# A change to a kernel

A Trainium2 kernel in Tile. Each change is traced through the code before it is run; then its result is given, and at the end why.

## The inputs

From the reference program:

~~~python
D_MODEL = 1024
BATCH = 1
SEQ = 512
DEPTH = 2
CTX_LEN = 256
GRID_W = 64
A_WIDTH = 512
A_GROUPS = 4
CHUNK = 128
B_HEADS = 8
B_QK_DIM = 64
B_V_DIM = 2 * B_QK_DIM
B_WIDTH = B_HEADS * B_V_DIM
QK_COLS = 2 * B_HEADS * B_QK_DIM
Q_BLOCK = 128
ROPE_THETA = 10000.0
C_WIDTH = 512
CONV_W = 3
N_BRANCH = 3
D_FF = 2816
EPS = 1e-6
A_U = 0
A_V = A_U + A_WIDTH
B_Q = A_V + A_WIDTH
B_K = B_Q + QK_COLS
B_V = B_K + QK_COLS
C_IN = B_V + B_WIDTH
GATE = C_IN + 3 * C_WIDTH
IN_COLS = GATE + N_BRANCH * D_MODEL
kernel_name = 'hybrid_sgu_diffattn_shortconv_dit'
_drawn_inputs = setup_inputs
def setup_inputs(seed: int = 0) -> dict:
    key = jax.random.key(seed)
    ks = jax.random.split(key, 32)
    D = D_MODEL
    def nrm(k, shape, scale):
        return jax.random.normal(k, shape, jnp.float32) * scale
    return {
        'x': nrm(ks[0], (BATCH, SEQ, D), 1.0),
        'c': nrm(ks[1], (BATCH, D), 1.0),
        'ctx': nrm(ks[2], (BATCH, CTX_LEN, D), 1.0),
        'c_ctx': nrm(ks[3], (D,), 1.0),
        'ada_w': nrm(ks[4], (DEPTH, D, 6 * D), 0.5 * D ** -0.5),
        'ada_b': nrm(ks[5], (DEPTH, 6 * D), 0.02),
        'norm1_g': 1.0 + nrm(ks[6], (DEPTH, D), 0.02),
        'norm2_g': 1.0 + nrm(ks[7], (DEPTH, D), 0.02),
        'w_in': nrm(ks[8], (DEPTH, D, IN_COLS), D ** -0.5),
        'sgu_ln_g': 1.0 + nrm(ks[9], (DEPTH, A_WIDTH), 0.02),
        'sgu_w': nrm(ks[10], (DEPTH, A_GROUPS, CHUNK, CHUNK), CHUNK ** -0.5),
        'sgu_b': 1.0 + nrm(ks[11], (DEPTH, A_GROUPS, CHUNK), 0.02),
        'q_norm_g': 1.0 + nrm(ks[12], (DEPTH, B_QK_DIM), 0.02),
        'k_norm_g': 1.0 + nrm(ks[13], (DEPTH, B_QK_DIM), 0.02),
        'lam_q1': nrm(ks[14], (DEPTH, B_QK_DIM), 0.1),
        'lam_k1': nrm(ks[15], (DEPTH, B_QK_DIM), 0.1),
        'lam_q2': nrm(ks[16], (DEPTH, B_QK_DIM), 0.1),
        'lam_k2': nrm(ks[17], (DEPTH, B_QK_DIM), 0.1),
        'subln_g': 1.0 + nrm(ks[18], (DEPTH, B_V_DIM), 0.02),
        'conv_w': nrm(ks[19], (DEPTH, CONV_W, C_WIDTH), CONV_W ** -0.5),
        'w_br_a': nrm(ks[20], (DEPTH, A_WIDTH, D), A_WIDTH ** -0.5),
        'w_br_b': nrm(ks[21], (DEPTH, B_WIDTH, D), B_WIDTH ** -0.5),
        'w_br_c': nrm(ks[22], (DEPTH, C_WIDTH, D), C_WIDTH ** -0.5),
        'w_out': nrm(ks[23], (DEPTH, D, D), D ** -0.5),
        'ffn_up': nrm(ks[24], (DEPTH, D, 2 * D_FF), D ** -0.5),
        'ffn_conv_w': nrm(ks[25], (DEPTH, CONV_W, 2 * D_FF), CONV_W ** -0.5),
        'ffn_conv_b': nrm(ks[26], (DEPTH, 2 * D_FF), 0.02),
        'ffn_down': nrm(ks[27], (DEPTH, D_FF, D), D_FF ** -0.5),
    }
def setup_inputs(seed=0):
    import zlib
    import numpy as np
    out = dict(_drawn_inputs(seed))
    spreads = {}
    factors = {'norm1_g': 4.613,
     'norm2_g': 17.838,
     'sgu_ln_g': 50.845,
     'sgu_b': 50.054,
     'q_norm_g': 32.15,
     'k_norm_g': 27.687,
     'lam_q1': 3.558,
     'lam_k1': 11.266,
     'lam_q2': 3.613,
     'lam_k2': 4.852,
     'subln_g': 200.0,
     'ffn_conv_b': 21.031}
    for name, (base, spread) in spreads.items():
        noise = np.random.default_rng([zlib.crc32(name.encode()), seed]).standard_normal(out[name].shape)
        drawn = base * np.exp(spread * noise) if base else spread * noise
        out[name] = __import__('jax').numpy.asarray(drawn.astype(out[name].dtype))
    for name, factor in factors.items():
        out[name] = (out[name] * factor).astype(out[name].dtype)
    return out
~~~

## The kernel

This version passes the check below. Parts that the changes do not touch are left out, as marked.

~~~python
import math
from contextlib import ExitStack
from itertools import islice
import numpy as np
import concourse.bass as bass
import concourse.tile as tile
from concourse import mybir
from concourse.masks import make_identity
F32 = mybir.dt.float32
F32R = mybir.dt.float32r
I32 = mybir.dt.int32
AF = mybir.ActivationFunctionType
ALU = mybir.AluOpType
AX = mybir.AxisListType
PSUM = bass.MemoryType.PSUM
DRAM = bass.MemoryType.DRAM
NL, NC, T, D = 512, 256, 768, 1024
# ... lines 18 to 29 left out
N_VS = 2
def weave(*gens):
    act = [[g, 0.0, float(tot)] for g, tot in gens]
    while act:
        act.sort(key=lambda e: e[1] / e[2])
        e = act[0]
        try:
            e[1] += next(e[0])
        except StopIteration:
            act.remove(e)
# ... lines 40 to 44 left out
        self.keys, self.loaded, self.split = [], 0, 0
# ... lines 46 to 50 left out
            t = self.pool.tile([128, 1024], F32, tag="wraw", bufs=self.rbufs, name="wraw")
# ... lines 52 to 78 left out
        self.nc, self.dram, self.pool, self.bufs, self.limit = nc, dram, pool, bufs, 0
# ... lines 80 to 89 left out
        self.pool, self.bufs = pool, bufs
# ... lines 91 to 97 left out
class Net:
# ... lines 99 to 102 left out
    def rsqrt(self, pool, v, n, tag):
        y = pool.tile([128, n], F32, tag=tag + "y", bufs=1, name="rsy")
        t = pool.tile([128, n], F32, tag=tag + "t", bufs=1, name="rst")
        nv = pool.tile([128, n], F32, tag=tag + "n", bufs=1, name="rsn")
        self.rsqrt_in(y, v, t, nv)
        return y
    def rsqrt_in(self, y, v, t, nv):
        nc = self.nc
        nc.vector.tensor_scalar(y.bitcast(I32), v.bitcast(I32), 1, None, ALU.logical_shift_right)
        nc.vector.tensor_scalar(y.bitcast(I32), y.bitcast(I32), -1, 0x5F3759DF, ALU.mult, ALU.add)
        nc.vector.tensor_scalar(nv, v, -0.5, None, ALU.mult)
        for _ in range(3):
            nc.vector.tensor_tensor(t, y, y, ALU.mult)
            nc.vector.tensor_tensor(t, t, nv, ALU.mult)
            nc.vector.scalar_tensor_tensor(y, t, 1.5, y, ALU.add, ALU.mult)
    def split(self, hi, lo, x):
        self.nc.scalar.copy(hi, x)
        self.nc.vector.tensor_tensor(lo, x, hi.bitcast(F32), ALU.subtract)
    def gemm(self, w, ks, xs, segs, pss, c0=0, first=True, last=True):
# ... lines 122 to 135 left out
        segs = segs or self.segs
        w = w or self.ws.take(*key)
        pss = [self.mm.tile([128, 512], F32, tag="mm", name="mm") for _ in segs]
# ... lines 139 to 151 left out
    def ada_pe(self, l, n):
        nc = self.nc
        ps = self.ad.tile([128, 512], F32, tag="ad", name="ad")
# ... lines 155 to 166 left out
        def fin():
            pt = self.ad.tile([128, 512], F32, tag="ad", name="ad")
# ... lines 169 to 173 left out
    def ada_dve(self, l, n):
# ... lines 175 to 177 left out
        for q in range(8):
# ... lines 179 to 181 left out
            for s in range(ns):
                sc = self.silu[:, q, s:s + 1]
# ... lines 184 to 190 left out
        def fin():
            pt = self.ad.tile([128, 512], F32, tag="ad", name="ad")
            for s in range(ns):
                for i in range(4):
                    nc.tensor.matmul(pt[:, 4 * s + i:4 * s + i + 1], lhsT=acc[s][:, i * 128:(i + 1) * 128],
                                     rhs=self.ones[:, 0:1], start=True, stop=True)
            self.ada_fin([pt[:, 4 * s:4 * s + 4] for s in range(ns)], l, n)
        yield fin
    def ada_chunks(self, f, lst):
        pend = None
        for l, n in lst:
            for i, r in enumerate(f(l, n)):
                if pend and i == 1:
                    pend()
                    pend = None
                if callable(r):
                    pend = r
                else:
                    yield r
        if pend:
            pend()
        yield 500
# ... lines 213 to 217 left out
    def scales_set(self, sc, l, which, c0=0, c1=8):
        g = (PC_N1, PC_N2)[which]
        for s, (a, _) in enumerate(sc):
            self.nc.vector.scalar_tensor_tensor(a[:, c0:c1], self.mod[l][s][:, 24 * which + 8 + c0:24 * which + 8 + c1],
                                                1.0, self.pc[l][:, g + c0:g + c1], ALU.add, ALU.mult)
    def sq_acc(self, pool, k, x, o, m):
# ... lines 224 to 228 left out
        else:
            s = pool.tile([128, T], F32, tag="nsq", bufs=2, name="nsq")
            nc.scalar.activation(s[:, o:o + m], x, AF.Square)
            nc.vector.tensor_tensor(self.acc[:, o:o + m], self.acc[:, o:o + m], s[:, o:o + m], ALU.add)
    def norm_stat(self, o, m):
        nc = self.nc
        nb = m // 128
        ps = self.ad.tile([128, 512], F32, tag="ad", name="st")
        for b in range(nb):
            nc.tensor.matmul(ps[:, b:b + 1], lhsT=self.acc[:, o + b * 128:o + (b + 1) * 128],
                             rhs=self.ones[:, 0:1], start=True, stop=True)
        v = self.small.tile([128, nb], F32, tag=f"nv{nb}", bufs=2, name="nv")
        nc.vector.tensor_scalar(v, ps[:, 0:nb], 1.0 / D, EPS, ALU.mult, ALU.add)
        return self.rsqrt(self.small, v, nb, f"n{nb}")
    def norm_rows(self, dst, r, m):
        nc = self.nc
        ps = self.ad.tile([128, 512], F32, tag="ad", name="st")
        for b in range(m // 128):
            nc.tensor.matmul(ps[:, b * 128:(b + 1) * 128], lhsT=r[:, b:b + 1].to_broadcast([128, 128]),
                             rhs=self.ident, start=True, stop=True)
        nc.scalar.copy(dst, ps[:, :m])
    def norm_h(self):
        self.h = []
        for k in range(8):
            hh = self.slots.tile([128, T], F32R, tag=f"H{2 * k}", name="hh")
            hl = self.slots.tile([128, T], F32R, tag=f"H{2 * k + 1}", name="hl")
            self.h.append((hh, hl))
    def norm_apply(self, tmp, sc, xs, rb, seg, cut=8):
        nc = self.nc
        o, m, s = seg
        a, b = sc[s]
        def scaled(k):
            t = tmp()[:, :m]
            nc.vector.scalar_tensor_tensor(t, xs[k], a[:, k:k + 1], rb, ALU.mult, ALU.mult)
            return t
        t = None
        for k in range(8):
# ... lines 266 to 269 left out
            nc.vector.scalar_tensor_tensor(hl, t, b[:, k:k + 1], hh.bitcast(F32), ALU.add, ALU.subtract)
            t = t1
            yield
    def halves(self, pkeys, segs, evac):
        ws, pss = [], []
        def step(k, part, which=None):
            o = part[0]
            for i, key in enumerate(pkeys):
# ... lines 278 to 283 left out
                if len(pss[i]) == j:
                    pss[i].append(self.mm.tile([128, 512], F32, tag="mm", name="mm"))
# ... lines 286 to 297 left out
    def startup(self, xp, xt, load_x, pkeys, evac):
# ... lines 299 to 304 left out
        ada = self.ada_chunks(self.ada_pe, [(0, 0), (0, 2)])
        for k in range(8):
            next(ada)
            if len(xt) < 8:
                load_x()
            next(ada)
            for o, m, _ in (pa, pb):
# ... lines 312 to 316 left out
        for _ in ada:
            pass
        self.ws.split_to(2)
        sc = self.scales(0, 0)
        self.scales_set(sc, 0, 0, 0, 4)
# ... lines 322 to 328 left out
        ga, gb = (self.norm_apply(tmp, sc, [x[:, o:o + m] for x in xt], rb[:, o:o + m], (o, m, s), 4)
                  for o, m, s in (pa, pb))
        g1 = self.ada_chunks(self.ada_dve, [(0, 1)])
        g3 = self.ada_chunks(self.ada_pe, [(0, 3)])
        next(ga)
        for k in range(4):
            for _ in range(2):
                next(g1)
                next(g3)
            if k < 3:
                next(ga)
# ... lines 340 to 342 left out
        next(g3)
        for k in range(4):
            next(gb)
        for q in (g1, g3):
            for _ in q:
                pass
        self.scales_set(sc, 0, 0, 4, 8)
        next(ga)
        for k in range(4):
            step(k, pb)
        for k in range(4, 8):
            step(k, pa)
            next(ga if k < 7 else gb)
        for k in range(4, 8):
            if k > 4:
                next(gb)
# ... lines 359 to 364 left out
    def boundary(self, pool, l, which, xt, pkeys, segs, evac, tail, xb=None, tmpb=None):
        parts = self.parts()
        (ao, am, _), (bo, bm, _) = parts
        sc = self.scales(l, which)
        self.scales_set(sc, l, which)
# ... lines 370 to 379 left out
        for i, w in enumerate(ws):
            ps = self.mm.tile([128, 512], F32, tag="mm", name="mm")
            self.gemm(w, ks, xs, [parts[0]], [ps])
            resid(m0 + i, parts[0], ps)
        for i, w in enumerate(ws):
            ps = self.mm.tile([128, 512], F32, tag="mm", name="mm")
# ... lines 386 to 395 left out
        ga = self.norm_apply(tmp, sc, xa, rb[:, ao:ao + am], parts[0])
        next(ga)
        for k in range(8):
# ... lines 399 to 402 left out
            if k < 7:
                next(ga)
# ... lines 405 to 411 left out
        gb = self.norm_apply(tmp if both else tmpb, sc, [x[:, bo:bo + bm] for x in xt] if both else xb, rbb, parts[1])
        if both:
            for k in range(8):
                next(gb)
# ... lines 416 to 420 left out
    def attn_load(self, l):
        nc = self.nc
        rl = self.slots.tile([128, T], F32, tag="A7", name="rl")
        nc.gpsimd.dma_start(rl[:, 0:RW_N], self.d["rows"][l:l + 1, :].to_broadcast([128, RW_N]))
        cs = self.slots.tile([128, T], F32, tag="B0", name="cs")[:, 0:512].rearrange("p (i b c) -> p i b c", i=2, b=4)
        nc.gpsimd.dma_start(cs, self.d["rope"])
        return rl, cs
    def attn_setup(self, l, pool, rl, cs):
        nc = self.nc
        row = rl[:, 0:RW_N]
# ... lines 431 to 433 left out
        nc.vector.tensor_scalar(row[:, RW_QG:RW_QG + 64], row[:, RW_QG:RW_QG + 64], -0.125, None, ALU.mult)
        nc.vector.tensor_scalar(row[:, RW_QS:RW_QS + 64], row[:, RW_QS:RW_QS + 64], -0.125, None, ALU.mult)
        nc.vector.tensor_copy(self.gqk, row[:, 0:128].rearrange("p (q c) -> p q c", q=2))
        for i, (tab, r0) in enumerate(((self.cosg, RW_QG), (self.sing, RW_QS))):
            for q in range(2):
                for a in range(2):
                    nc.vector.tensor_tensor(
                        tab[:, q].rearrange("p (b a) c -> p b a c", a=2)[:, :, a, :], cs[:, i],
                        row[:, r0 + 64 * q:r0 + 64 * q + 64].unsqueeze(1).to_broadcast([128, 4, 64]), ALU.mult)
        lt = rl[:, 512:640].rearrange("p (i c) -> p i c", i=2)
        lam = row[:, RW_LAM:RW_LAM + 256].rearrange("p (i s c) -> p i s c", i=2, s=2)
        nc.vector.tensor_tensor(lt, lam[:, :, 0, :], lam[:, :, 1, :], ALU.mult)
        ls = pool.tile([128, 2], F32, tag="ls", name="ls")
        nc.vector.tensor_reduce(ls, lt, AX.X, ALU.add)
# ... lines 448 to 450 left out
        nc.vector.tensor_scalar(self.neglam, ls[:, 1:2], ls[:, 0:1], -lam_init, ALU.subtract, ALU.add)
    def qk_proj(self, l, h, pool, st):
# ... lines 453 to 455 left out
        zs = pool.tile([128, 2, 6, 128], F32, tag="zs", bufs=1, name="zs")
        ss = pool.tile([128, 3, 8], F32, tag="ss", bufs=1, name="ss")
        def stats(c):
            q0 = 0 if l == 0 or c < 2 else 1
            sq = pool.tile([128, 2, 256], F32, tag="rt", bufs=2, name="sq")
            nc.scalar.activation(sq[:, q0:], zs[:, q0:, 2 * c:2 * c + 2, :].rearrange("p q b c -> p q (b c)"), AF.Square)
            nc.vector.tensor_reduce(ss[:, c, 4 * q0:], sq[:, q0:].rearrange("p q (s c) -> p (q s) c", c=64), AX.X, ALU.add)
        for b in range(6 if l == 0 else 4):
            ps = self.mm.tile([128, 512], F32, tag="mm", name="mm")
# ... lines 465 to 476 left out
            nc.scalar.copy(zs[:, :, b, :], ps[:, :256].rearrange("p (q c) -> p q c", q=2))
            if b % 2:
                stats(b // 2)
            yield 1300
        if l == 1:
            ps = self.mm.tile([128, 512], F32, tag="mm", name="mm")
# ... lines 483 to 487 left out
                nc.tensor.matmul(ps[:, :256], lhsT=hi[:, c:c + 128], rhs=hl[:, 512:768], start=False, stop=False)
                nc.tensor.matmul(ps[:, :256], lhsT=lo[:, c:c + 128], rhs=hh[:, 512:768], start=False, stop=(k == 7))
                if k == 3:
                    yield 1300
# ... lines 492 to 504 stand in the diff
        ssf = st["ss"].rearrange("p c s -> p (c s)")
        if l == 1:
            nc.vector.memset(ssf[:, 16:20], 1.0)
        nc.vector.tensor_scalar(ssf, ssf, 1.0 / QD, EPS, ALU.mult, ALU.add)
        st["r"] = self.rsqrt(pool, ssf, 24, "qk")
    def qk_rope(self, l, c, pool, st):
        nc = self.nc
        q0 = 0 if l == 0 or c < 2 else 1
        nq = 2 - q0
        zn = st["zs"][:, q0:, 2 * c:2 * c + 2, :].rearrange("p q b (a e) -> p q (b a) e", a=2)
        rr = st["r"][:, 8 * c + 4 * q0:8 * c + 8].rearrange("p (q s) -> p q s", q=nq)
        nc.vector.tensor_tensor(zn, zn, rr.unsqueeze(3).to_broadcast([128, nq, 4, 64]), ALU.mult)
        yt = pool.tile([128, 2, 4, 64], F32, tag="ry", bufs=2, name="ry")
        y = yt[:, q0:]
        if c < 2:
            t2 = pool.tile([128, 2, 4, 64], F32, tag="rt", bufs=2, name="rt")
            cg, sg = self.cosg[:, :, 4 * c:4 * c + 4, :], self.sing[:, :, 4 * c:4 * c + 4, :]
            nc.vector.tensor_tensor(t2[:, :, :, 0:32], zn[:, :, :, 32:64], sg[:, :, :, 0:32], ALU.mult)
            nc.vector.tensor_tensor(t2[:, :, :, 32:64], zn[:, :, :, 0:32], sg[:, :, :, 32:64], ALU.mult)
            nc.vector.tensor_tensor(y, zn, cg, ALU.mult)
            nc.vector.tensor_tensor(y, y, t2, ALU.add)
        else:
            nc.vector.tensor_tensor(y, zn, self.gqk[:, q0:].unsqueeze(2).to_broadcast([128, nq, 4, 64]), ALU.mult)
        return yt, q0
    def qk_hl(self, yt, q0, pool):
        nc = self.nc
        qs = None
        if q0 == 0:
            qs = pool.tile([128, 4, 192], F32R, tag="qs", bufs=2, name="qs")
            nc.scalar.copy(qs.rearrange("p s (v e) -> p s v e", v=3)[:, :, 0::2, :],
                           yt[:, 0].unsqueeze(2).to_broadcast([128, 4, 2, 64]))
            nc.vector.tensor_tensor(qs[:, :, 64:128], yt[:, 0], qs[:, :, 0:64].bitcast(F32), ALU.subtract)
        ks = pool.tile([128, 4, 128], F32R, tag="ks", bufs=2, name="ks")
        nc.scalar.copy(ks[:, :, 0:64], yt[:, 1])
        nc.vector.tensor_tensor(ks[:, :, 64:128], yt[:, 1], ks[:, :, 0:64].bitcast(F32), ALU.subtract)
        return qs, ks
    def qk_tr(self, l, h, pool, st):
# ... lines 542 to 548 stand in the diff
            for v in range(3):
                if v < 2 and c == 2 and l == 1:
                    continue
                pt = self.mm.tile([128, 512], F32R, tag="mm", name="mmT")
                for a in range(2):
                    for b in range(2):
                        src = qs[:, 2 * b + a, 64 * v:64 * v + 128] if v < 2 else ks[:, 2 * b + a, :]
                        nc.tensor.transpose(pt[:, (2 * a + b) * 128:(2 * a + b + 1) * 128], src, self.identr)
                pf = pt.bitcast(F32)
                if v < 2:
                    nc.scalar.copy(qT[:, v, :, t0:t0 + 256], pf.rearrange("p (a t) -> p a t", a=2))
# ... lines 560 to 570 stand in the diff
        w = self.ws.take("v", l, h)
        zv = self.slots.tile([128, T], F32, tag="B0", name="zv")
        for o, m, _ in ((0, 512, 0), (512, 256, 1)):
            ps = self.mm.tile([128, 512], F32, tag="mm", name="mm")
            for q in range(4):
# ... lines 576 to 580 left out
            nc.scalar.copy(zv[:, o:o + m], ps[:, :m])
            yield 2.6 * m
        st["zv"] = zv
    def v_tr(self, l, h, pool, st):
# ... lines 585 to 589 left out
        for b0, nb in ((0, 4), (4, 2)):
            pt = self.mm.tile([128, 512], F32, tag="mm", name="mmT")
            for b in range(nb):
                nc.tensor.transpose(pt[:, b * 128:(b + 1) * 128], zv[:, (b0 + b) * 128:(b0 + b + 1) * 128], self.ident)
            pv = pt[:, :nb * 128].rearrange("p (b e) -> p b e", b=nb)
            nc.scalar.copy(vh[:, b0:b0 + nb, :], pv)
            nc.vector.tensor_tensor(vl[:, b0:b0 + nb, :], pv, vh[:, b0:b0 + nb, :].bitcast(F32), ALU.subtract)
            yield 430
    def c_first(self, key, pss, segs):
        _, l, b, i = key
        nc = self.nc
        if b == 1:
            self.cp[i] = self.slots.tile([128, T], F32, tag=("A4", "A5")[i], name="cp")
        for (o, m, _), ps in zip(segs, pss):
            p = self.cp[i][:, o:o + m]
            if b == 1:
                nc.scalar.copy(p, ps[:, :m])
            else:
                nc.vector.tensor_tensor(p, p, ps[:, :m], ALU.mult)
    def c_fill(self, l, pool, scr):
        nc = self.nc
        segs = self.segs
        n = sum(s[1] for s in segs)
        pc = self.pc[l]
        def half(b, i, evac, kind="c", mid=None):
            w = self.ws.take(kind, l, b, i) if kind == "c" else self.ws.take(kind, l, i)
            for o, m, _ in segs:
                ps = self.mm.tile([128, 512], F32, tag="mm", name="mm")
# ... lines 618 to 626 left out
        def mul(dst):
            def f(o, m, ps):
                nc.vector.tensor_tensor(dst[:, o:o + m], dst[:, o:o + m], ps[:, :m], ALU.mult)
            return f
        ps = self.cp
        def first(i):
            ps[i] = self.slots.tile([128, T], F32, tag="B7", name="cp")
            return half(1, i, lambda o, m, q: nc.scalar.copy(ps[i][:, o:o + m], q[:, :m]))
# ... lines 635 to 645 left out
        for i in range(N_VS):
            v = self.slots.tile([128, T], F32, tag=("B0", "B7")[i], name="vg")
            self.vg.append(v)
            yield half(0, i, lambda o, m, q: nc.scalar.copy(v[:, o:o + m], q[:, :m]), "vs")
    def scores(self, pool, st, t0, k0, nk):
# ... lines 651 to 666 left out
        for a in range(2):
            if nk > 256:
                nc.vector.tensor_reduce(mn[:, a:a + 1], ss[a], AX.X, ALU.min)
            if self.np % 3 < 2:
                pa = self.slots.tile([128, T], F32, tag=f"B{3 + 2 * (self.np % 3) + a}", name="pa")
# ... lines 672 to 678 left out
    def combine(self, p, sm, nk):
# ... lines 680 to 683 left out
        nc.vector.tensor_scalar(p[0][:, :nk], p[0][:, :nk], rc[:, 0:1], None, ALU.mult)
        nc.vector.tensor_tensor(c1, rc[:, 1:2], self.neglam, ALU.mult)
        nc.vector.scalar_tensor_tensor(p[1][:, :nk], p[1][:, :nk], c1, p[0][:, :nk], ALU.mult, ALU.add)
        return p[1]
    def to_at(self, st, a, nk, j, pool):
# ... lines 689 to 692 left out
        for b0 in range(0, nk // 128, 4):
            nb = min(4, nk // 128 - b0)
            pt = self.mm.tile([128, 512], F32, tag="mm", name="mmT")
            for b in range(nb):
                nc.tensor.transpose(pt[:, b * 128:(b + 1) * 128], a[:, (b0 + b) * 128:(b0 + b + 1) * 128], self.ident)
            pv = pt[:, :nb * 128].rearrange("p (b e) -> p b e", b=nb)
            dh = st["ah"][:, b0:b0 + nb, j * 128:j * 128 + 128]
            dl = st["al"][:, b0:b0 + nb, j * 128:j * 128 + 128]
            nc.scalar.copy(dh, pv)
            nc.vector.tensor_tensor(dl, pv, dh.bitcast(F32), ALU.subtract)
    def av(self, st, kt0, nkt, yb, t0):
        nc = self.nc
        po = self.mm.tile([128, 512], F32, tag="mm", name="mmT")
# ... lines 706 to 710 left out
        nc.scalar.copy(yb[:, t0:t0 + 256], po[:, :256])
    def attn(self, l, h, pool, st):
        yb = self.slots.tile([128, T], F32, tag=f"A{h}", name="yb")
        self.yb[h] = yb
        seq = [(0, 0, T), (128, 0, T), (256, 0, T), (384, 0, T)]
        if l == 0:
            seq += [(512, 512, NC), (640, 512, NC)]
        n = len(seq)
        sc, am = {}, {}
        for i in range(n + 4):
            if i >= 4 and (i - 4) % 2:
                tt, kk, nn = seq[i - 4]
                self.av(st, kk // 128, nn // 128, yb, tt - 128)
                yield 1000
            if 0 <= i - 3 < n:
                self.to_at(st, am.pop(i - 3), seq[i - 3][2], (i - 3) % 2, pool)
                yield 700
            if i < n:
                sc[i] = self.scores(pool, st, *seq[i])
            if 0 <= i - 1 < n:
                am[i - 1] = self.combine(*sc.pop(i - 1))
            yield 1300
    def subln(self, l, pool):
        nc = self.nc
        segs = self.segs
        nb = sum(s[1] for s in segs) // 128
        n = nb * 128
        sq = {}
        zsel = pool.tile([128, T], F32R, tag="yk", name="zsel")
        nc.vector.memset(zsel.bitcast(F32)[:, 0:256], 0.0)
        nc.vector.memset(zsel.bitcast(F32)[:, 127:128], 1.0)
        def square(h):
            q = self.slots.tile([128, T], F32, tag=("B6", "B1")[h % 2], name="ssq")
            nc.scalar.activation(q[:, :n], self.yb[h][:, :n], AF.Square)
            hi = pool.tile([128, T], F32R, tag="yk", name="sqh")
            lo = pool.tile([128, T], F32R, tag="yk", name="sql")
            self.split(hi[:, :n], lo[:, :n], q[:, :n])
# ... lines 748 to 751 left out
        pss = [self.ad.tile([128, 512], F32, tag="ad", name="ssum") for _ in segs]
        for h in range(8):
            if h < 5:
                square(h + 3)
            for i, w in enumerate(sq.pop(h)):
                for (o, m, _), ps in zip(segs, pss):
# ... lines 758 to 760 left out
        v = pool.tile([128, T], F32, tag="yk", name="srs")
        for (o, m, _), ps in zip(segs, pss):
            nc.vector.tensor_scalar(v[0:8, o:o + m], ps[0:8, :m], 1.0 / VD, EPS, ALU.mult, ALU.add)
        yield 1500
        pt = self.ad.tile([128, 512], F32, tag="ad", name="ssum")
# ... lines 766 to 793 stand in the diff
            s = src[:, o:o + m] if srcs is None else srcs[i][:, :m]
            if bias is None:
                nc.scalar.activation(dst[:, o:o + m], s, AF.Identity, scale=w[1])
            else:
                nc.scalar.activation(dst[:, o:o + m], s, AF.Identity, scale=w[1], bias=bias)
            nc.vector.scalar_tensor_tensor(dst[:, o + 1:o + m], s[:, :m - 1], w[0], dst[:, o + 1:o + m],
                                           ALU.mult, ALU.add)
            nc.vector.scalar_tensor_tensor(dst[:, o:o + m - 1], s[:, 1:], w[2], dst[:, o:o + m - 1],
                                           ALU.mult, ALU.add)
    def load_c(self, l, pool, scr):
# ... lines 804 to 813 stand in the diff
            yh = pool.tile([128, T], F32R, tag="yk", name="yh")
# ... lines 815 to 820 stand in the diff
        segs = self.segs
        n = sum(s[1] for s in segs)
        nb = n // 128
        pc = self.pc[l]
        wst = pool.tile([128, 4, 128], F32, tag="wst", name="wst")
        nc.gpsimd.dma_start(wst, self.d["wst"][l])
        bb = pool.tile([128, 4, 128], F32, tag="bb", name="bb")
        nc.gpsimd.dma_start(bb, self.d["sgub"][l:l + 1].to_broadcast([128, 4, 128]))
# ... lines 829 to 831 left out
        for i in range(N_VS, 4):
            pv = self.fm(("vs", l, i))
            v = self.slots.tile([128, T], F32, tag=f"B{i}", name="vg")
            for (o, m, _), ps in zip(segs, pv):
# ... lines 836 to 842 left out
        def ugate(g):
            pu = self.fm(("u", l, g))
            u = self.slots.tile([128, T], F32, tag=("B4", "B5")[g % 2], name="ug")
            for (o, m, _), ps in zip(segs, pu):
# ... lines 847 to 850 left out
        for b in range(nb):
            pt = self.mm.tile([128, 512], F32, tag="mm", name="mm")
            for i in range(4):
                nc.tensor.transpose(pt[:, i * 128:(i + 1) * 128], vg[i][:, b * 128:(b + 1) * 128], self.ident)
            nc.scalar.copy(vt[:, b, :], pt)
# ... lines 856 to 858 left out
        ve = pool.tile([128, nb], F32, tag="ve", name="ve")
        nc.vector.tensor_scalar(ve, mv[:, 0:nb, 1], EPS, None, ALU.add)
        r = self.rsqrt(pool, ve, nb, "ln")
        for b in range(nb):
            nc.vector.tensor_scalar(vt[:, b, :], vt[:, b, :], mv[:, b, 0:1], r[:, b:b + 1], ALU.subtract, ALU.mult)
# ... lines 864 to 870 stand in the diff
                for b in range(m // 128):
                    nc.tensor.matmul(ps[:, b * 128:(b + 1) * 128], lhsT=vt[:, o // 128 + b, g * 128:(g + 1) * 128],
                                     rhs=wst[:, g, :], start=True, stop=True)
                nc.vector.scalar_tensor_tensor(
# ... lines 875 to 881 stand in the diff
            self.ya.append((yh, yl))
            if g == 0:
                lc = self.load_c(l, pool, self.cscr)
                next(lc)
            if g + 2 < 4:
                ugate(g + 2)
                yield 7800
        for _ in lc:
            pass
        yield 1300
    def gate(self, l, b, j, pool):
        nc = self.nc
        pg = self.fm(("g", l, b, j))
        s = pool.tile([128, T], F32, tag="t1", bufs=2, name="sg")
        for (o, m, _), ps in zip(self.segs, pg):
            nc.scalar.activation(s[:, o:o + m], ps[:, :m], AF.Sigmoid)
        return s
    def merge_ac(self, l, pool):
        nc = self.nc
        segs = self.segs
        n = sum(s[1] for s in segs)
        self.mp = []
# ... lines 904 to 917 stand in the diff
            self.mp.append(mp)
            yield 7800
    def merge_b(self, l, pool):
        nc = self.nc
        segs = self.segs
        n = sum(s[1] for s in segs)
        ybs = []
        for h in range(8):
            yh = pool.tile([128, T], F32R, tag="yk", name="ybh")
            yl = pool.tile([128, T], F32R, tag="yk", name="ybl")
            self.split(yh[:, :n], yl[:, :n], self.yb[h][:, :n])
            ybs.append((yh, yl))
        self.m = []
        for j in range(8):
            sb = self.gate(l, 1, j, pool)
            yield 7800
            pb = self.fm(("wb", l, j), xs=ybs)
            for (o, m, _), ps in zip(segs, pb):
                nc.vector.tensor_tensor(sb[:, o:o + m], sb[:, o:o + m], ps[:, :m], ALU.mult)
            nc.gpsimd.tensor_tensor(sb[:, :n], sb[:, :n], self.mp[j][:, :n], ALU.add)
            mh = self.slots.tile([128, T], F32R, tag=f"A{j}", name="mh")
            ml = self.slots.tile([128, T], F32R, tag=f"B{j}", name="ml")
            self.split(mh[:, :n], ml[:, :n], sb[:, :n])
            self.m.append((mh, ml))
            yield 7800
    def residual(self, dst, x, ps, g, j, seg):
        _, m, s = seg
        self.nc.vector.scalar_tensor_tensor(dst, ps[:, :m], self.mod[self.l][s][:, g + j:g + j + 1], x,
                                            ALU.mult, ALU.add)
# ... lines 947 to 963 left out
    def ffn(self, l, pool, resid):
        nc = self.nc
        segs = self.segs
        n = sum(s[1] for s in segs)
        pc = self.pc[l]
        for gi, (j0, j1) in enumerate(GROUPS):
            act = []
            for j in range(j0, j1):
# ... lines 972 to 981 left out
                def glu(cs=cs, i=j - j0):
                    nc.gpsimd.tensor_tensor(cs[1][:, :n], cs[1][:, :n], cs[0][:, :n], ALU.mult)
                    ah = self.slots.tile([128, T], F32R, tag=f"A{i}", name="ah")
                    al = self.slots.tile([128, T], F32R, tag=f"B{i}", name="al")
                    self.split(ah[:, :n], al[:, :n], cs[1][:, :n])
# ... lines 987 to 999 left out
    def run(self):
        tc, nc, d = self.tc, self.nc, self.d
        S_FULL, S_LAT = ((0, 512, 0), (512, 256, 1)), ((0, 512, 0),)
        def psum_all():
            es = ExitStack()
            self.ad = es.enter_context(tc.tile_pool(name="ad", bufs=2, space=PSUM))
            self.mm = es.enter_context(tc.tile_pool(name="mm", bufs=6, space=PSUM))
            return es
        def run(g):
            for _ in g:
                pass
        with tc.tile_pool(name="const", bufs=1) as const, tc.tile_pool(name="w", bufs=1) as wp, \
                tc.tile_pool(name="slots", bufs=1) as slots, tc.tile_pool(name="scr", bufs=1, space=DRAM) as scr:
            self.slots, self.small = slots, const
            cc = const.tile([128, 8, 2], F32, name="cc")
            nc.scalar.dma_start(cc, d["cc"])
            self.silu = const.tile([128, 8, 2], F32, name="silu")
            nc.scalar.activation(self.silu, cc, AF.Silu)
            self.ws = Stream(nc, d["w"], wp, 2, 3)
            self.ast = Raw(nc, d["ada"], None, 0)
            self.ident = const.tile([128, 128], F32, name="ident")
# ... lines 1021 to 1026 stand in the diff
            for l in range(2):
                t = const.tile([128, PC_N], F32, name=f"pc{l}")
                nc.scalar.dma_start(t, d["pcol"][l])
                self.pc.append(t)
                self.mod.append([const.tile([128, 48], F32, name=f"mod{l}{s}") for s in range(2)])
# ... lines 1032 to 1046 left out
            ada_m = {0: [(0, n) for n in range(4, 12)], 1: [(1, n) for n in range(4, 12)]}
            ada_f = {0: [(1, n) for n in range(4)], 1: []}
            for l in range(2):
# ... lines 1050 to 1060 left out
                with tc.tile_pool(name="attn", bufs=1) as ap, tc.tile_pool(name="pmm", bufs=4, space=PSUM) as self.mm, \
                        tc.tile_pool(name="ps", bufs=2, space=PSUM) as self.sp:
                    self.ws.lo_eng = nc.gpsimd
                    st = [dict() for _ in range(8)]
                    def fill(count):
                        while count:
                            g = next(cgen, None)
                            if g is None:
                                return
                            yield from g
                            count -= 1
                    chalf = 7800 if l == 0 else 5200
                    def project(h):
# ... lines 1074 to 1090 stand in the diff
                        for _ in range(8):
                            next(gb)
# ... lines 1093 to 1105 stand in the diff
                self.subg = const.tile([128, 1], F32, tag="subg", bufs=1, name="subg")
                nc.vector.tensor_scalar(self.subg, self.pc[l][:, PC_SUB:PC_SUB + 1], 1.0 - lam_init, None, ALU.mult)
                with tc.tile_pool(name="yk", bufs=16) as yk:
                    class PP:
                        def __init__(self, tmp):
                            self.tmp = tmp
                        def tile(self, shape, dt, tag=None, bufs=None, name=None):
                            if tag == "yk":
                                return yk.tile(shape, dt, tag=tag, name=name)
                            return self.tmp.tile(shape, dt, tag=tag, bufs=bufs or 1, name=name)
                    with tc.tile_pool(name="tmpa", bufs=1) as tmp:
                        pp = PP(tmp)
                        weave((self.branch_a(l, pp), 62000 - 7800 * N_VS), (self.subln(l, pp), 20000))
                    with tc.tile_pool(name="tmpb", bufs=1) as tmp:
                        pp = PP(tmp)
                        def merge():
# ... lines 1122 to 1128 stand in the diff
                n = sum(s[1] for s in self.segs)
                for k in range(8):
                    t = xp.tile([128, T], F32, tag=f"x{k}", name="x")
                    nc.gpsimd.dma_start(t[:, :n], d["xT"][k] if l == 0 else xscr[k])
                    xt.append(t)
                tail = self.w_out(l, xp, xt)
                with tc.tile_pool(name="ff", bufs=1) as fp:
# ... lines 1136 to 1139 left out
                    def resid(mt, s, ps, last, l=l):
                        o, m, _ = s
                        x = y = xt[mt][:, o:o + m]
                        if last and l == 0 and o:
                            if not xb:
                                for tag in ("A6", "B6", "B7"):
                                    t = slots.tile([128, T], F32, tag=tag, name="xb")
# ... lines 1147 to 1156 left out
                    weave((self.ffn(l, fp, resid), 530000),
                          (self.ada_chunks(self.ada_dve, ada_f[l]), 10000 * len(ada_f[l]) + 1000))
# ... lines 1159 to 1169 left out
SHAPES = {
    "w": (N_HALF, 128, 1024), "ada": (N_ADA, 128, 1024), "cc": (128, 8, 2), "xT": (8, 128, T),
    "pcol": (2, 128, PC_N), "rows": (2, RW_N), "rope": (128, 2, 4, 64), "wst": (2, 128, 4, 128), "sgub": (2, 4, 128),
# ... lines 1173 to 1226 left out
def layout(x, net):
# ... lines 1228 to 1249 left out
    ar["rope"] = rope_tables()
# ... lines 1251 to 1262 left out
~~~

## The check

Each version is built for the chip and then run in the instruction-level simulator with its race detector on. The run must end, and the outputs must be finite and agree with the reference within bounds. A version can fail by a data race, a semaphore race, a deadlock, NaN or inf, wrong values, a read of memory that it has not written, or a refusal by the build. The simulator fills memory that was never written with NaN and refuses most reads of bytes that still belong to an earlier tile. Tile gives a tile its slot at its first write; tiles of one tag take their slots in the order in which the code first writes them, while other ready work may be reordered; a deadlock over slots is found when the kernel is built. The race detector takes semaphore waits and drains, with what follows from them, as order. Queue order serves between TensorE's matmuls and transposes, except in the row-tile case below; on another engine it does not order a compute instruction's write after an earlier compute instruction's read, whatever the distance. It also counts as data races, when nothing orders them, two engines on one PSUM bank and 32-partition quadrant, reads included; two matmuls from different row tiles of one tiling mode into one bank and quadrant; and two Pool instructions in which different Q7 cores both read or both write the same 16 partitions, the cores being counted from each operand's start partition. A wait on an engine's compute instruction covers its earlier compute instructions. Most reads of SBUF or PSUM bytes last written under another tensor's name are refused, padding included.

## Change 1, to the kernel above

~~~diff
--- before.py
+++ after.py
@@ -492,13 +492,14 @@
             self.ws.ahead()
             kc = pool.tile([128, 2, 4, 64], F32, tag="ry", bufs=2, name="kc").rearrange("p q s c -> p (q s c)")[:, :256]
             nc.scalar.copy(kc, ps[:, :256])
+            def kc_tr():
+                pt = self.mm.tile([128, 512], F32, tag="mm", name="mmT")
+                for b in range(2):
+                    nc.tensor.transpose(pt[:, b * 128:(b + 1) * 128], kc[:, b * 128:(b + 1) * 128], self.ident)
+                nc.scalar.copy(zs[:, 1, 4:6, :], pt[:, :256].rearrange("p (b c) -> p b c", b=2))
+                stats(2)
+            st["kc"] = kc_tr
             yield 1300
-            pt = self.mm.tile([128, 512], F32, tag="mm", name="mmT")
-            for b in range(2):
-                nc.tensor.transpose(pt[:, b * 128:(b + 1) * 128], kc[:, b * 128:(b + 1) * 128], self.ident)
-            nc.scalar.copy(zs[:, 1, 4:6, :], pt[:, :256].rearrange("p (b c) -> p b c", b=2))
-            stats(2)
-            yield 300
         st["zs"], st["ss"] = zs, ss
     def qk_norm(self, l, h, pool, st):
         nc = self.nc
@@ -542,7 +543,8 @@
         nc = self.nc
         qT = pool.tile([128, 2, 2, T], F32R, tag="qT", bufs=1, name="qT")
         kT = [self.slots.tile([128, T], F32R, tag=f"B{1 + a}", name="kT") for a in range(2)]
-        yield 500
+        y = {1: self.qk_rope(l, 1, pool, st)}
+        yield 1500
         for c in range(3):
             qs, ks = st.pop(("rope", c))
             t0 = c * 256
@@ -560,11 +562,13 @@
                 else:
                     for a in range(2):
                         nc.scalar.copy(kT[a][:, t0:t0 + 256], pf[:, 256 * a:256 * a + 256])
-                    if c == 0:
-                        y2 = self.qk_rope(l, 2, pool, st)
-                    if c == 1:
-                        st["rope", 2] = self.qk_hl(*y2, pool)
-                yield 600
+                if c == 0 and v == 1:
+                    st["rope", 1] = self.qk_hl(*y[1], pool)
+            if c == 0:
+                y[2] = self.qk_rope(l, 2, pool, st)
+            if c == 1:
+                st["rope", 2] = self.qk_hl(*y[2], pool)
+            yield 1700
         st["q"], st["k"] = qT, kT
     def v_proj(self, l, h, pool, st):
         nc = self.nc
@@ -766,28 +770,32 @@
         for b in range(nb):
             nc.tensor.transpose(pt[:, b * 8:b * 8 + 8], v[0:8, b * 128:(b + 1) * 128], self.ident[0:8, 0:8])
         v2 = pool.tile([128, T], F32, tag="yk", name="srs")
-        vv, y, t, nv = (v2[:, 64 * i:64 * i + 8 * nb] for i in range(4))
+        vv, w, t, nv = (v2[:, 64 * i:64 * i + 8 * nb] for i in range(4))
+        y = v2[:, 256:256 + 40 * nb].rearrange("p (b c) -> p b c", c=40)
+        nc.vector.memset(y, 0.0)
         nc.vector.tensor_copy(vv, pt[:, 0:8 * nb])
-        self.rsqrt_in(y, vv, t, nv)
+        self.rsqrt_in(w, vv, t, nv)
+        for c in (0, 32):
+            nc.vector.tensor_copy(y[:, :, c:c + 8], w.rearrange("p (b c) -> p b c", c=8))
         yield 3500
-        rh = pool.tile([128, T], F32R, tag="yk", name="rh")
-        rl = pool.tile([128, T], F32R, tag="yk", name="rl")
+        rr = self.slots.tile([128, T], F32R, tag="B7", name="rr")
         for o, m, _ in segs:
             pt = self.ad.tile([128, 512], F32, tag="ad", name="ssum")
             for b in range(m // 128):
-                c = o // 16 + 8 * b
-                nc.tensor.transpose(pt[0:8, b * 128:(b + 1) * 128], y[:, c:c + 8], self.ident)
-            self.split(rh[0:8, o:o + m], rl[0:8, o:o + m], pt[0:8, :m])
-        yield 2500
+                nc.tensor.transpose(pt[0:40, b * 128:(b + 1) * 128], y[:, o // 128 + b, :], self.ident)
+            nc.scalar.copy(rr[0:40, o:o + m], pt[0:40, :m])
+            nc.vector.tensor_tensor(rr[32:40, o:o + m], pt[32:40, :m], rr[32:40, o:o + m].bitcast(F32), ALU.subtract)
+        self.rr = rr
+    def subln_apply(self):
+        nc = self.nc
         for h in range(8):
-            sel = self.identr[0:8, h:h + 1].to_broadcast([8, 128])
-            for o, m, _ in segs:
+            sel = self.sel2[0:40, h:h + 1].to_broadcast([40, 128])
+            for o, m, _ in self.segs:
                 ps = self.mm.tile([128, 512], F32, tag="mm", name="mm")
-                nc.tensor.matmul(ps[:, :m], lhsT=sel, rhs=rh[0:8, o:o + m], start=True, stop=False)
-                nc.tensor.matmul(ps[:, :m], lhsT=sel, rhs=rl[0:8, o:o + m], start=False, stop=True)
+                nc.tensor.matmul(ps[:, :m], lhsT=sel, rhs=self.rr[0:40, o:o + m], start=True, stop=True)
                 nc.vector.scalar_tensor_tensor(self.yb[h][:, o:o + m], self.yb[h][:, o:o + m], self.subg,
                                                ps[:, :m], ALU.mult, ALU.mult)
-            yield 700
+            yield 15000
     def conv(self, dst, src, w, bias, segs, srcs=None):
         nc = self.nc
         for i, (o, m, _) in enumerate(segs):
@@ -804,10 +812,12 @@
         n = sum(s[1] for s in self.segs)
         self.yc = []
         cl = []
-        for i in range(4):
-            c = self.slots.tile([128, T], F32, tag=f"B{i}", name="cl")
+        def load(i):
+            c = self.slots.tile([128, T], F32, tag=("B0", "B2", "B3", "B0")[i], name="cl")
             self.nc.gpsimd.dma_start(c[:, :n], scr[i][:, :n])
             cl.append(c)
+        for i in range(3):
+            load(i)
         yield 1000
         for i in range(4):
             c = cl[i]
@@ -815,6 +825,8 @@
             yl = pool.tile([128, T], F32R, tag="yk", name="yl")
             self.split(yh[:, :n], yl[:, :n], c[:, :n])
             self.yc.append((yh, yl))
+            if i == 0:
+                load(3)
             yield 1000
     def branch_a(self, l, pool):
         nc = self.nc
@@ -864,7 +876,7 @@
         ugate(1)
         yield 7800
         for g in range(4):
-            mx = self.slots.tile([128, T], F32, tag=("B6", "B7")[g % 2], name="mx")
+            mx = self.slots.tile([128, T], F32, tag=("B6", "B1")[g % 2], name="mx")
             lng = pc[:, PC_LNG + g:PC_LNG + g + 1]
             for o, m, _ in segs:
                 ps = self.mm.tile([128, 512], F32, tag="mm", name="mm")
@@ -875,7 +887,7 @@
                     mx[:, o:o + m].rearrange("p (b c) -> p b c", c=128), ps[:, :m].rearrange("p (b c) -> p b c", c=128),
                     lng, bb[:, g, :].unsqueeze(1).to_broadcast([128, m // 128, 128]), ALU.mult, ALU.add)
             u = us.pop(g)
-            nc.gpsimd.tensor_tensor(mx[:, :n], mx[:, :n], u[:, :n], ALU.mult)
+            (nc.gpsimd if g < 2 else nc.vector).tensor_tensor(mx[:, :n], mx[:, :n], u[:, :n], ALU.mult)
             yh = pool.tile([128, T], F32R, tag="yk", name="yh")
             yl = pool.tile([128, T], F32R, tag="yk", name="yl")
             self.split(yh[:, :n], yl[:, :n], mx[:, :n])
@@ -904,14 +916,14 @@
         for j in range(8):
             sa = self.gate(l, 0, j, pool)
             yield 7800
+            sc = self.gate(l, 2, j, pool)
+            yield 7800
             w = self.ws.take("wac", l, j)
             pa = self.fm(None, ks=[0, 1, 2, 3], xs=self.ya, w=w, c0=0)
             mp = self.slots.tile([128, T], F32, tag=f"B{j}", name="mp")
             for (o, m, _), ps in zip(segs, pa):
                 nc.vector.tensor_tensor(mp[:, o:o + m], sa[:, o:o + m], ps[:, :m], ALU.mult)
             pcx = self.fm(None, ks=[0, 1, 2, 3], xs=self.yc, w=w, c0=4)
-            yield 7800
-            sc = self.gate(l, 2, j, pool)
             for (o, m, _), ps in zip(segs, pcx):
                 nc.vector.tensor_tensor(sc[:, o:o + m], sc[:, o:o + m], ps[:, :m], ALU.mult)
             nc.gpsimd.tensor_tensor(mp[:, :n], mp[:, :n], sc[:, :n], ALU.add)
@@ -1021,6 +1033,8 @@
             make_identity(nc, self.ident)
             self.identr = const.tile([128, 128], F32R, name="identr")
             nc.scalar.copy(self.identr, self.ident)
+            self.sel2 = const.tile([40, 8], F32R, name="sel2")
+            nc.vector.tensor_tensor(self.sel2, self.ident[0:40, 0:8], self.ident[0:40, 32:40], ALU.add)
             self.ones = const.tile([128, 128], F32, name="ones")
             nc.vector.memset(self.ones, 1.0)
             self.pc, self.mod = [], []
@@ -1074,17 +1088,18 @@
                         yield from self.qk_proj(l, h, ap, st[h])
                         vp = self.v_proj(l, h, ap, st[h])
                         yield next(vp)
+                        if l:
+                            st[h]["kc"]()
+                            yield next(vp)
                         self.qk_norm(l, h, ap, st[h])
                         yield next(vp)
                         yield next(vp)
                         y = self.qk_rope(l, 0, ap, st[h])
                         yield next(vp)
                         st[h]["rope", 0] = self.qk_hl(*y, ap)
-                        y = self.qk_rope(l, 1, ap, st[h])
                         yield from vp
-                        st[h]["rope", 1] = self.qk_hl(*y, ap)
-                    def turn(h, count):
-                        weave((self.qk_tr(l, h, ap, st[h]), 6800), (fill(count), count * chalf))
+                    def turn(h):
+                        weave((self.qk_tr(l, h, ap, st[h]), 6800), (fill(1), chalf))
                         run(self.v_tr(l, h, ap, st[h]))
                     p0 = project(0)
                     if gb:
@@ -1093,13 +1108,14 @@
                             next(p0)
                     self.attn_setup(l, ap, *tabs)
                     run(p0)
-                    turn(0, 1)
+                    turn(0)
                     for h in range(8):
+                        a = self.attn(l, h, ap, st[h]), 20200 if l == 0 else 15200
                         if h < 7:
-                            weave((self.attn(l, h, ap, st[h]), 20200 if l == 0 else 15200), (project(h + 1), 23500))
-                            turn(h + 1, 1)
+                            weave(a, (project(h + 1), 23500))
+                            turn(h + 1)
                         else:
-                            weave((self.attn(l, h, ap, st[h]), 20200 if l == 0 else 15200), (fill(99), (1 + N_VS) * chalf))
+                            weave(a, (fill(99), (1 + N_VS) * chalf))
                 self.ws.lo_eng = nc.vector
                 mmp = psum_all()
                 lam_init = 0.8 - 0.6 * math.exp(-0.3 * l)
@@ -1122,7 +1138,7 @@
                             yield from self.merge_ac(l, pp)
                             yield from self.merge_b(l, pp)
                         self.ast.start(tmp, len(ada_m[l]), 2, nc.gpsimd)
-                        weave((merge(), 312000), (self.ada_chunks(self.ada_dve, ada_m[l]), 9000 * len(ada_m[l]) + 1000))
+                        weave((merge(), 312000), (self.subln_apply(), 312000), (self.ada_chunks(self.ada_dve, ada_m[l]), 9000 * len(ada_m[l]) + 1000))
                 xpool = tc.tile_pool(name=f"x{l + 1}", bufs=1)
                 xp = xpool.__enter__()
                 xt = []
~~~

### Trace

1. Hunks in order.
- `qk_proj`: the l=1 transpose of `kc` (tag `ry`, 2 bufs) and `stats(2)` move into the closure `st["kc"]`.
- `qk_tr`: `qk_rope(1)` and `qk_hl` for c=1 move in from `project`; tags `ry`, `rt`, `qs`, `ks`.
- `subln`: `y` becomes a [128, nb, 40] view of `v2`; `rh`, `rl` (tag `yk`) give way to `rr` in slot `B7`; new generator `subln_apply`.
- `load_c`: tags B0, B2, B3, B0; load 3 follows split 0.
- `branch_a`: `mx` odd tag B7 becomes B1; the multiply for g≥2 goes to VectorE.
- `merge_ac`: gate 2 moves ahead of the `wac` weights; tag `t1`, 2 bufs.
- `run`: new `sel2` [40, 8] F32R; the `kc` call in `project`; `turn` loses `count`; `subln_apply` is woven with `merge()`.

2. `kc` closure. Is `ss` complete before `qk_norm`? `st[h]["kc"]()` stands before `self.qk_norm`, and it writes `zs[:, 1, 4:6, :]` and `ss[:, 2, 4:]` through its own references. `vp` holds yields per segment in lines left out; the printed loop has `for q in range(4)` over two segments. The passing code draws 4 `next(vp)` before `yield from vp`, the new code 5 for l=1. Whether a fifth exists rests on lines 576 to 580, which are left out. Only two yields are printed while four are already drawn, so those lines yield inside the q loop.

3. Tag `ry`, 2 slots, l=1. Write order per head: `kc`, rope 0, rope 1, rope 2. Rope 1 takes the slot of `kc`, read by `kc_tr` long before. Rope 2 takes the slot of rope 0, whose readers are in `qk_hl` in `project`. The next `kc` takes rope 1's slot, read at c=0, v=1. Every slot is freed by earlier code.

4. Tags `qs`, `ks`, 2 slots each. hl0 is written in `project`, hl1 at c=0, v=1, while `ks` 0 still awaits v=2: two live tiles. hl2 is written after all of c=1, so set 0 is dead. `st.pop(("rope", 1))` at c=1 finds the entry set at c=0, v=1; `("rope", 2)` is set at the end of c=1. The `continue` for l=1, c=2 skips nothing that is needed, since `q0` = 1 gives `qs = None` there.

5. `subln` shapes. For l=0, nb = 6: `y` covers columns 256..496 of 768, and `vv, w, t, nv` start at 0, 64, 128, 192 with 48 columns each, so they are disjoint. `nc.vector.memset(y, 0.0)` covers columns 8..31 of each block. The transpose input is [128, 40], the output `pt[0:40, b*128:(b+1)*128]`. Block index `o // 128 + b` gives 0..3 for o=0 and 4, 5 for o=512; the old `c = o // 16 + 8 * b` gave 32, 40, which are blocks 4, 5.

6. Values. Rows 0..7 of `rr` hold the rounded hi part, rows 8..31 zeros, rows 32..39 become `pt - hi`. The subtraction starts both inputs at partition 32, one in PSUM and one in SBUF, in place and element for element. `sel2[k, h]` is 1 for k = h and k = 32 + h, so the matmul over 40 partitions gives hi + lo for head h. Both inputs of the `sel2` add start at partition 0; 0 and 1 are exact. The ScalarE copy and VectorE read of `pt` are chained through `rr`. The arithmetic matches the old two-matmul form.

7. `load_c` and `mx`. B0, B2, B3 earlier hold `vg` tiles, read by the transposes into `vt` before g=0. `load(3)` on B0 follows the split that reads `cl[0]`. `mx` for g=1 takes B1, shared with `ssq` of odd h; each `ssq` is read by the `split` right after its write, so it holds nothing long. `mx` g=3 waits on the split of `mx` g=1. These chains close.

8. Slot B7 in the merge. `rr` is last read at h=7 of `subln_apply`; `mp` for j=7 writes B7. Does program order put the read first? All three generators start at progress 0. `subln_apply` yields 15000 of 312000, so h is traced when the others pass 15000·h: h=7 at about 105000 of merge. `merge_ac` yields 3 × 7800 = 23400 per j, so j=7 starts at 163800 and writes `mp` after 179400. `rr` is released before that. `merge_b` starts at 187200, so its reads of `self.yb[h]` come after every scaling. The totals agree: 8·23400 + 8·15600 = 312000.

9. Tag `t1`. `sa` and `sc` of one j fill both slots; `sa` of j+1 needs `sa` of j released, which happens at the `mp` multiply, traced earlier. `mm` has 6 banks: each gate, `pa` and `pcx` takes 2 tiles for l=0, each read directly after its matmuls, and `subln_apply` takes one at a time. The order of `ws.take` becomes g0, g2, `wac`; `Stream.take` lies in lines left out. `self.keys, self.loaded, self.split = [], 0, 0` shows a key list, and the diff changes no plan of keys elsewhere.

10. Tag `yk`, 16 slots. Old order: `zsel`, 16 `sqh/sql`, `v`, `v2`, `rh`, `rl`, with `ya` (8) and `yc` (8) woven in. `ya` and `yc` live to the end of `merge_ac`, filling all 16 slots. With `rr` outside the pool, nothing else of `yk` must outlive `subln`, as `v2` is last read by the transposes. Pressure falls by two tiles. In `merge_b`, `ybh/ybl` need slots freed by `merge_ac` j=7, traced before them.

11. B7 before `rr`. With N_VS = 2, `c_fill` puts `vg[1]` in B7, read by the transposes in `branch_a`. `rr` is written at the end of `subln`, after its yields of 1500, 3500 and those left out. Removing 2500 + 5600 of yields makes `subln` finish at about 71% of its 20000 total. The `vg` transposes follow two `vs` projections and `ugate(0)` near the start of `branch_a`, at about 23400 of 46400 (50%) if each yields 7800. Should `rr` be traced first, its write waits until `vg[1]` is released, or the build deadlocks if that release depends on work behind the write. The yields that fix the order are left out; the old code reached this same point at 14300/20000 ≈ 71%, beyond 50%, which puts the transposes first.

12. Weighing. No step reached a fault. The open points are the `vp` yield count for l=1 (step 2), the stream order (step 9) and a builder check on F32R operands over 40 partitions, on which the Trainium skill does not say. The riskiest new access is `rr` in B7, read across the merge; `yield 15000` closes it by tracing h=7 near 105000, ahead of the `mp` write at 179400. The forecast is a pass.

Verdict before the run: it passes the check (chance of passing: 66 in 100).

### Result

The version passed the check.

## Why change 1 passed

A near version deadlocked:

~~~text
DeadlockException: Deadlock detected!
Tile wraw_6781 (needed by I-6782, InstDMACopy from kernel.py::52) is waiting for a slot of tag 'wraw' (without tag= or offset=, a tile's tag is its name) of pool 'w' (bufs=2); all of that tag's slots are held by wraw_6586, wraw_6693.
Tile mx_6711 (needed by I-6717, InstTensorScalarPtr from kernel.py::879) is waiting for a slot of tag 'B1' of pool 'slots' (bufs=1); all of that tag's slots are held by cl_6633.
[cut]
~~~

From that version to this one (the hunks that bear on the fault; 4 others are left out):

~~~diff
--- before.py
+++ after.py
@@ -810,8 +813,10 @@
         self.yc = []
         cl = []
-        for i in range(4):
-            c = self.slots.tile([128, T], F32, tag=f"B{i}", name="cl")
+        def load(i):
+            c = self.slots.tile([128, T], F32, tag=("B0", "B2", "B3", "B0")[i], name="cl")
             self.nc.gpsimd.dma_start(c[:, :n], scr[i][:, :n])
             cl.append(c)
+        for i in range(3):
+            load(i)
         yield 1000
         for i in range(4):
@@ -821,4 +826,6 @@
             self.split(yh[:, :n], yl[:, :n], c[:, :n])
             self.yc.append((yh, yl))
+            if i == 0:
+                load(3)
             yield 1000
     def branch_a(self, l, pool):
~~~

The tightest place is slot `B1` of pool `slots` (one buffer). To free `B7` for `rr`, the change moves odd `mx` tiles to `("B6", "B1")[g % 2]`. The near version kept ``tag=f"B{i}"`` in `load_c`, so `next(lc)` at `g == 0` loaded `cl[1]` into `B1`. The only reader of `cl[1]` is the `split` under `for _ in lc`, after the `g` loop.

Tile's slot rules decide the case: a slot is freed only after its tile's readers, and tiles of one tag are first written in code order. The code then gives the cycle. `mx` of g=1 needs `B1`. The `split` of `cl[1]` writes `yk` tiles that come after the `yh`, `yl` of g=1, and those need that `mx`. The message names the first link: `mx_6711` waits for `B1`, held by `cl_6633`. The printed part of the message does not show the `yk` link; it follows from the code and the write order within a tag. The `wraw` wait is likely a consequence. The build finds this, so no program results.

The line that holds is `("B0", "B2", "B3", "B0")[i]`, which leaves `B1` out. `load(3)` comes after the split of `cl[0]`, so `B0` is free for it. In the original kernel `mx` used `B6` and `B7`, which `cl` never took. A chip run of this version: not run.

The trace in hindsight, recounted.

Step 7 decided it: it listed the `cl` tags and put `mx` in `B1`. It tested `B1` only against `ssq` and the earlier `mx`, though, and never stated that `cl` must stay out of `B1`. Step 12 ranked `rr` in `B7` as the riskiest access, while the near run broke at `B1`. The sums of step 8 hold: 105000, 163800, 179400, 187200, 312000.

Steps 2 and 9 rested on left-out lines. Step 11 rested on unprinted yields for its 50% and 71%. The pass settles, for build and simulator only, the fifth `next(vp)`, the `ws.take` order, the `B7` handover from `vg[1]` and the 40-partition F32R matmul.

To carry over. When a tile moves to another single-buffer tag, list every other tile with that tag and check that each holder's last reader is traced before the next tile's first write. A prefetch loaded early and consumed after the loop, such as `cl`, is the holder to test first.
